# A change to a kernel

A Trainium2 kernel in Tile. Each change is traced through the code before it is run; then its result is given, and at the end why.

## The inputs

From the reference program:

~~~python
D_MODEL = 1024
BATCH = 1
SEQ = 256
DEPTH = 2
N_MIXERS = 2
N_A_LAYERS = (DEPTH + 1) // 2
N_B_LAYERS = DEPTH // 2
CHUNK = 128
GATE_WIDTH = D_MODEL
GATE_GROUPS = 8
GATE_GROUP_DIM = GATE_WIDTH // GATE_GROUPS
WINDOW_DILATIONS = ((128, 1), (512, 4), (2048, 16))
N_DIL_GROUPS = len(WINDOW_DILATIONS)
ATT_HEADS = 8
HEAD_DIM = 64
ATT_WIDTH = ATT_HEADS * HEAD_DIM
N_BUCKETS = 32
MAX_EXACT = N_BUCKETS // 2
REL_MAX_DISTANCE = max(w for w, _ in WINDOW_DILATIONS)
D_FF = 4 * D_MODEL
EPS = 1e-6
NEG_INF = -1e30
CHUNK_2 = 64
POOL_WINDOWS = (2, 4, 8, 16)
N_POOL_GROUPS = len(POOL_WINDOWS)
POOL_GROUP_DIM = D_MODEL // N_POOL_GROUPS
CONV_WIDTH = 3
D_FF_2 = ((8 * D_MODEL // 3 + 255) // 256) * 256
N_SUB = 3
N_MOD = 3
RMS_EPS = 1e-6
N_POOL_LAYERS = (DEPTH + 1) // 2
N_CONV_LAYERS = DEPTH // 2
_drawn_inputs = setup_inputs
def setup_inputs(seed=0):
    out = dict(first_inputs(seed))
    for name, value in second_inputs(seed + 1).items():
        if name != "x":
            out[name + "_2"] = value
    return out
def setup_inputs(seed=0):
    import zlib
    import numpy as np
    out = dict(_drawn_inputs(seed))
    spreads = {}
    factors = {'a_ln_b': 4.474}
    for name, (base, spread) in spreads.items():
        noise = np.random.default_rng([zlib.crc32(name.encode()), seed]).standard_normal(out[name].shape)
        drawn = base * np.exp(spread * noise) if base else spread * noise
        out[name] = __import__('jax').numpy.asarray(drawn.astype(out[name].dtype))
    for name, factor in factors.items():
        out[name] = (out[name] * factor).astype(out[name].dtype)
    return out
~~~

## The kernel

This version passes the check below. Parts that the changes do not touch are left out, as marked.

~~~python
import math
from contextlib import ExitStack
import numpy as np
import concourse.bass as bass
import concourse.tile as tile
from concourse import mybir
from concourse.masks import make_identity
from concourse._compat import with_exitstack
F32 = mybir.dt.float32
F32R = mybir.dt.float32r
AF = mybir.ActivationFunctionType
ALU = mybir.AluOpType
AX = mybir.AxisListType
PSUM = bass.MemoryType.PSUM
P = 128
T = 256
D = 1024
KD = D // P
EPS = 1e-6
NEG = -1e30
# ... lines 21 to 42 stand in the diff
        for kind, j in self.events:
            if kind == "h":
                o += [(up, l * self.n + u) for u in range(self.head)]
            elif kind == "u":
                o.append((up, l * self.n + j))
            elif kind in "dr":
                while got * 2 < (j + 1) * self.per:
# ... lines 50 to 52 left out
MLP = Plan(16, 2, 2, 3, 3)
GLU = Plan(22, 1, 2, 3, 6)
# ... lines 55 to 57 left out
def two_blocks(ctx: ExitStack, tc: tile.TileContext, a, out):
    nc = tc.nc
    V, S, G, PE = nc.vector, nc.scalar, nc.gpsimd, nc.tensor
    keep = ctx.enter_context(tc.tile_pool(name="keep", bufs=1))
    wraw = ctx.enter_context(tc.tile_pool(name="wraw", bufs=RAW))
# ... lines 63 to 70 stand in the diff
    ps_w = ctx.enter_context(tc.tile_pool(name="ps_w", bufs=4, space=PSUM))
    dram = ctx.enter_context(tc.tile_pool(name="dram", bufs=1, space=bass.MemoryType.DRAM))
    def bank_a():
        return ps_a.tile([P, 512], F32, tag="acc", name="acc")
    def bank_w():
        return ps_w.tile([P, 512], F32, tag="wk", name="wk")
    def acc_banks():
        return [[bank_a() for _ in range(2)] for _ in range(2)]
    x = keep.tile([P, 2, D], F32, name="x")
    for t in range(2):
        nc.sync.dma_start(x[:, t, :], a["x"][t * P:(t + 1) * P, :])
    vecs = keep.tile([P, N_VEC, KD], F32, name="vecs")
# ... lines 83 to 94 stand in the diff
    S.activation(cond, vecs[:, V_C, :], AF.Silu)
    order = []
    def add(name, first, n):
        order.extend((name, first + u) for u in range(n))
    add("a_in", 0, 8)
    add("a_out", 0, 4)
    order.extend(MLP.order("w_up", "w_down", 0))
# ... lines 102 to 116 left out
    merged = []
# ... lines 118 to 126 left out
    st = {"load": 0, "done": 0, "used": 0, "split": 0, "live": 0}
    raws, ready, mods, ada_acc = {}, {}, {}, {}
    later = []
    def load_to(n):
        while st["load"] < min(n, len(merged)):
            i = st["load"]
            _, name, idx = merged[i]
            r = wraw.tile([P, UNIT], F32, tag="raw", name="raw")
            r = r[:, :a[name].shape[2]]
# ... lines 136 to 173 stand in the diff
            for h in range(2):
                n = r.shape[1] // 2
                hi = whi_p.tile([P, HALF], F32R, tag="whi", name="whi")[:, :n]
                lo = wlo_p.tile([P, HALF], F32R, tag="wlo", name="wlo")[:, :n]
                part = r[:, h * n:(h + 1) * n]
                S.activation(hi, part, AF.Copy)
                V.tensor_tensor(lo, part, hi.bitcast(F32), op=ALU.subtract)
                w.append((hi, lo))
            ready[st["split"]] = w
            st["split"] += 1
            st["live"] += 2
            return
        v, part = divmod(idx, 4)
        if part == 0:
            acc = adap.tile([P, D], F32, tag="acc", name="ada_acc")
            G.memset(acc, 0.0)
            S.dma_start(acc[0:1, :], a["ada_b"][v:v + 1, :])
            ada_acc[v] = acc
        acc = ada_acc[v]
        for k in range(2):
            c = part * 2 + k
# ... lines 195 to 201 stand in the diff
        while st["split"] <= u or (st["split"] < min(u + 1 + ahead, len(order)) and st["live"] + 2 <= HALVES):
            load_to(st["done"] + RAW)
            process(st["done"])
            st["done"] += 1
        assert st["live"] <= HALVES
        st["used"] += 1
        return ready.pop(u)
    def used(halves=2):
        st["live"] -= halves
    load_to(RAW)
    def spread(ap):
# ... lines 213 to 226 stand in the diff
        G.tensor_tensor(y, ms, mhalf, op=ALU.pow)
        z = sm.tile([P, 1], F32, tag="z", name="z")
        V.scalar_tensor_tensor(z, y, ms, y, op0=ALU.mult, op1=ALU.mult)
        V.tensor_scalar(z, z, -0.5, 1.5, op0=ALU.mult, op1=ALU.add)
# ... lines 231 to 288 stand in the diff
        return hi[:, at:at + 256], lo[:, at:at + 256]
    def up_unit(w, bank=bank_w):
        b = bank()
        for c in range(2):
            ps = b[:, c * T:(c + 1) * T]
            cs = slice(c * P, (c + 1) * P)
            for k in range(KD):
                hi, lo = cols(w, k)
                PE.matmul(ps, lhsT=hi[:, cs], rhs=hT_hi[:, k, :], start=(k == 0), stop=False)
                PE.matmul(ps, lhsT=hi[:, cs], rhs=hT_lo[:, k, :], start=False, stop=False)
                PE.matmul(ps, lhsT=lo[:, cs], rhs=hT_hi[:, k, :], start=False, stop=(k == KD - 1))
        used()
        return b
    class Head:
        def __init__(self, pool, name, first, n):
            self.pool, self.n = pool, n
# ... lines 305 to 313 stand in the diff
                if u % 2 == 0:
                    out_.append(bank_a())
                o = out_[-1][:, (u % 2) * 256:(u % 2 + 1) * 256]
                ks = slice(t * P, (t + 1) * P)
                for k in range(KD):
                    hi, lo = cols(w, k)
                    PE.matmul(o, lhsT=hT_hi[:, k, ks], rhs=hi, start=(k == 0), stop=False)
                    PE.matmul(o, lhsT=hT_hi[:, k, ks], rhs=lo, start=False, stop=False)
# ... lines 322 to 328 stand in the diff
                for i, b in enumerate(self.tiles[t]):
# ... lines 330 to 343 stand in the diff
            for n, o in enumerate(outs):
                PE.matmul(o, lhsT=hi, rhs=w[wi][:, n * width:(n + 1) * width], start=(start and wi == 0), stop=False)
        for n, o in enumerate(outs):
            PE.matmul(o, lhsT=lo, rhs=w[0][:, n * width:(n + 1) * width], start=False, stop=stop)
    def down(acc, items, first, last):
        n_i = len(items)
        for t in range(2):
            for n in range(2):
                cs = slice(n * 512, (n + 1) * 512)
                for i, (lhs, w) in enumerate(items):
# ... lines 354 to 375 stand in the diff
        def items(c):
            out_ = []
            for lhs in parts.pop(c):
                i = len_done[0]
                len_done[0] += 1
                if i // 2 not in dn_w:
                    dn_w[i // 2] = weights(dn, l * plan.n_dn + i // 2)
                out_.append((lhs, dn_w[i // 2][i % 2]))
            return out_
        len_done = [0]
        rest = []
        for kind, j in plan.events:
            if kind == "h":
                head = Head(pool, up, l * plan.n, plan.head)
# ... lines 390 to 407 stand in the diff
        V.memset(rb[32:33, :], NEG)
        S.dma_start(rb[0:32, :], a["rel_bias"])
        oh = pr.tile([33, 3, LINE], F32, name="oh")
        S.dma_start(oh, a["onehot"])
        for g in range(3):
            b = bank_w()
            PE.matmul(b[:8, :LINE], lhsT=rb[:, g * 8:(g + 1) * 8], rhs=oh[:, g, :], start=True, stop=True)
            ln = pr.tile([8, LINE], F32, tag="ln", name="ln")
            V.tensor_copy(ln, b[:8, :LINE])
            S.dma_start(line[g * 8:(g + 1) * 8, :], ln)
    with tc.tile_pool(name="mixa", bufs=1) as pa, tc.tile_pool(name="mixa2", bufs=2) as pa2:
# ... lines 419 to 429 stand in the diff
                    k = u * 2 + i
                    ks = slice(t * P, (t + 1) * P)
# ... lines 432 to 438 stand in the diff
            for n in range(2):
                S.activation(v[:, t, n * 512:(n + 1) * 512], acc[t][n], AF.Gelu, accum_out=s2[:, n:n + 1])
            mu = sm.tile([P, 1], F32, tag="mu", name="mu")
            V.tensor_scalar(mu, s2[:, 0:1], s2[:, 1:2], 1.0 / D, op0=ALU.add, op1=ALU.mult)
            V.tensor_scalar(v[:, t, :], v[:, t, :], mu, None, op0=ALU.subtract)
            r = rstd(v[:, t, :])
            scaled(v[:, t, :], v[:, t, :], r)
# ... lines 446 to 451 left out
        acc = acc_banks()
        bs3 = bs.rearrange("p (g t) -> p g t", g=KD)
        for c in range(KD):
            b = bank_w()
            for t in range(2):
                PE.matmul(b[:, t * P:(t + 1) * P], lhsT=v[:, t, c * P:(c + 1) * P], rhs=wsT[:, c, :], start=True, stop=True)
            g = pa2.tile([P, T], F32, tag="g", name="g")
            for t in range(2):
                V.tensor_tensor(g[:, t * P:(t + 1) * P], b[:, t * P:(t + 1) * P], bs3[:, c, :], op=ALU.add)
            V.tensor_tensor(g, g, uT[:, c, :], op=ALU.mult)
            split3(hT_hi[:, c, :], hT_lo[:, c, :], g)
        w = [z for u in range(4) for z in weights("a_out", u)]
# ... lines 464 to 472 stand in the diff
                V.tensor_tensor(r, r, r, op=ALU.mult)
                hi = pf.tile([P, 512], F32R, tag="hi", name="hi")
# ... lines 475 to 488 stand in the diff
                S.activation(v[:, t, 2 * i:2 * i + n, 0:256], b[:, :n * 256].rearrange("p (g c) -> p g c", g=n), AF.Copy)
        def v_pair(i):
            o = [bank_a() for _ in range(2)]
            for u in range(2):
                w = weights("qkv_v2", i * 2 + u)
                for k in range(u * 4, u * 4 + 4):
                    hi, lo = w[(k % 4) // 2]
                    cs = slice((k % 2) * 384, (k % 2 + 1) * 384)
# ... lines 497 to 500 left out
            at = 256 + i * P
            for t in range(2):
                S.activation(v[:, t, :, at:at + P], o[t][:, :384].rearrange("p (g c) -> p g c", g=3), AF.Copy)
        o_hi = pb.tile([P, 4, T], F32R, name="o_hi")
        o_lo = pb.tile([P, 4, T], F32R, name="o_lo")
        bias_t, qk, prob = {}, {}, {}
        def load_bias(h):
            t_ = bc.tile([P, 3, T], F32, tag="bc", name="bias")
# ... lines 509 to 511 left out
            bias_t[h] = t_
        def project(i):
            b = up_unit(weights("qkv_qk", i), bank_a)
            z = pb2.tile([P, 2, T], F32, tag="qk", name="qk", bufs=6)
# ... lines 516 to 521 stand in the diff
            bias = bias_t.pop(h)
            r0 = slice((h % 2) * 64, (h % 2) * 64 + 64)
            z = [qk[h // 2 * 3 + g] for g in range(3)]
            prob[h] = []
            for t in range(2):
                nk = (t + 1) * P
# ... lines 528 to 534 stand in the diff
                        PE.matmul(b[:, g * P:(g + 1) * P], lhsT=z[g][r0, 0, 0:P], rhs=z[g][r0, 1, 0:P], start=True, stop=True)
                    V.scalar_tensor_tensor(L, b[:, :384].rearrange("p (g k) -> p g k", g=3), 0.125, bias[:, :, P:T], op0=ALU.mult, op1=ALU.add)
                else:
                    for g in range(2):
                        PE.matmul(b[:, g * T:(g + 1) * T], lhsT=z[g][r0, 0, P:T], rhs=z[g][r0, 1, :], start=True, stop=True)
                    b2 = bank_w()
                    PE.matmul(b2[:, :T], lhsT=z[2][r0, 0, P:T], rhs=z[2][r0, 1, :], start=True, stop=True)
# ... lines 542 to 546 left out
                den = sm.tile([P, 1], F32, tag="den", name="den")
                S.activation(Lf, Lf, AF.Exp, bias=mx, scale=1.0, accum_out=den)
                V.reciprocal(den, den)
                V.tensor_scalar(Lf, Lf, den, None, op0=ALU.mult)
                prob[h].append(L)
        def values(h, oT):
            r0 = slice((h % 2) * 64, (h % 2) * 64 + 64)
            p0, p1 = prob.pop(h)
            pT = []
            for g in range(3):
                b = bank_w()
# ... lines 558 to 564 stand in the diff
                    S.activation(pT[g], b[:, :384], AF.Copy)
            for g in range(3):
                PE.matmul(oT[r0, 0:T], lhsT=v[:, 0, g, h * 64:(h + 1) * 64], rhs=pT[g][:, 0:T], start=(g == 0), stop=False)
            for g in range(3):
                PE.matmul(oT[r0, P:T], lhsT=v[:, 1, g, h * 64:(h + 1) * 64], rhs=pT[g][:, T:384], start=False, stop=(g == 2))
        load_bias(0)
        for i in range(3):
            project(i)
        w, items = [], []
        for hp in range(4):
            scores(2 * hp)
            scores(2 * hp + 1)
            if hp < 3:
                for i in range(3):
                    project(hp * 3 + 3 + i)
            if hp == 1:
                v_pair(0)
            elif hp == 3:
                v_pair(1)
                w = [z for u in range(2) for z in weights("b_out", u)]
                acc = acc_banks()
                items = [((o_hi[:, c, :], o_lo[:, c, :]), w[c]) for c in range(4)]
                down(acc, items[0:1], True, False)
# ... lines 588 to 609 stand in the diff
                S.activation(s, b[:, 0:T], AF.Silu)
                V.tensor_tensor(s, b[:, T:2 * T], s, op=ALU.mult)
                hi = pf.tile([P, T], F32R, tag="hi", name="hi")
# ... lines 613 to 621 stand in the diff
        acc = []
        def work(t):
            if t == 0:
# ... lines 625 to 630 stand in the diff
                    sh, nx = 1 << i, levels[g][i]
                    at = max(lo_, sh)
                    V.tensor_tensor(nx[:, :, at:hi_], cur[:, :, at:hi_], cur[:, :, at - sh:hi_ - sh], op=ALU.add)
                    if t == 0:
                        S.activation(nx[:, :, :sh], cur[:, :, :sh], AF.Copy)
                    cur = nx
                m = pf.tile([P, 2, P], F32, tag="m", name="m")
                V.scalar_tensor_tensor(m, cur[:, :, lo_:hi_], 1.0 / (2 << g), src[:, :, lo_:hi_], op0=ALU.mult, op1=ALU.subtract)
                if t == 0:
                    n = 16
                    V.tensor_tensor(m[:, :, :n], cur[:, :, :n], inv[:, g:g + 1, :].to_broadcast([P, 2, n]), op=ALU.mult)
                    V.tensor_tensor(m[:, :, :n], m[:, :, :n], src[:, :, :n], op=ALU.subtract)
                hi = pf.tile([P, 2, P], F32R, tag="mhi", name="mhi")
                lo = pf.tile([P, 2, P], F32R, tag="mlo", name="mlo")
                split3(hi, lo, m)
                o = acc[t][g // 2][:, (g % 2) * T:(g % 2 + 1) * T]
                for i in range(2):
# ... lines 648 to 665 stand in the diff
            bw.extend([b[:, 0:T], b[:, T:2 * T]])
            while len(bw) >= 3:
                c = len(parts)
                cg, vv, bg = bw[:3]
                del bw[:3]
                cs = pf.tile([P, T], F32, tag="cs", name="cs")
                S.activation(cs, cg, AF.Copy)
                uu = pf.tile([P, T], F32, tag="uu", name="uu")
                V.tensor_tensor(uu, vv, cs, op=ALU.mult)
                cv = pf.tile([P, T], F32, tag="cv", name="cv")
                V.tensor_scalar(cv, uu, vecs[:, V_CONV + 2, c:c + 1], None, op0=ALU.mult)
                V.scalar_tensor_tensor(cv[:, 1:], uu[:, :T - 1], vecs[:, V_CONV + 1, c:c + 1], cv[:, 1:], op0=ALU.mult, op1=ALU.add)
                V.scalar_tensor_tensor(cv[:, 2:], uu[:, :T - 2], vecs[:, V_CONV, c:c + 1], cv[:, 2:], op0=ALU.mult, op1=ALU.add)
                V.tensor_tensor(cv, bg, cv, op=ALU.mult)
                hi = pf.tile([P, T], F32R, tag="chi", name="chi", bufs=KD)
# ... lines 681 to 726 stand in the diff
    return min(31, 16 + int(math.log(max(d, 1) / 16) / math.log(2048 / 16) * 16))
def _onehot():
    oh = np.zeros((33, 3, LINE), np.float32)
    for g, (window, dil) in enumerate(WINDOW_DILATIONS):
# ... lines 731 to 737 left out
def _inv_cnt():
    pos = np.arange(1, 17, dtype=np.float32)
    return np.concatenate([np.float32(1.0) / np.minimum(pos, np.float32(w)) for w in (2, 4, 8, 16)])[None, :]
def _pack(i):
    def cols(w):
        n = w.shape[1] // 256
        return w.reshape(KD, P, n, 256).transpose(2, 1, 0, 3).reshape(n, P, UNIT)
    def rws(w):
# ... lines 746 to 753 stand in the diff
    o["ln_b"] = i["a_ln_b"].reshape(1, D)
    o["b_s"] = i["a_b_s"].reshape(1, D)
    o["w_s"] = i["a_w_s"][0].transpose(2, 0, 1)
# ... lines 757 to 798 left out
~~~

## The check

Each version is built for the chip and then run in the instruction-level simulator with its race detector on. The run must end, and the outputs must be finite and agree with the reference within bounds. A version can fail by a data race, a semaphore race, a deadlock, NaN or inf, wrong values, a read of memory that it has not written, or a refusal by the build. The simulator fills memory that was never written with NaN and refuses most reads of bytes that still belong to an earlier tile. Tile gives a tile its slot at its first write; tiles of one tag take their slots in the order in which the code first writes them, while other ready work may be reordered; a deadlock over slots is found when the kernel is built.

## Change 1, to the kernel above

~~~diff
--- before.py
+++ after.py
@@ -21,22 +21,26 @@
 UNIT = 2048
 HALF = 1024
 NF2 = 22
-V_MIX, V_MLP, V_N2, V_CONV, V_C, V_POOL = 0, 2, 4, 10, 13, 14
-N_VEC = 15
+V_CONV, V_C = 0, 3
+N_VEC = 4
 WINDOW_DILATIONS = ((128, 1), (512, 4), (2048, 16))
 LINE = 384
 class Plan:
     def __init__(self, n, per, lag, head, tail):
         self.n, self.per, self.head = n, per, head
         self.n_dn = n * per // 2
-        ev = [("h", 0), ("u", head), ("x", 0)]
+        ev = [("h", 0)]
         at = 0
-        for j in range(head + 1, n + lag):
-            if j < n:
-                ev.append(("u", j))
-            while at <= j - lag:
-                ev.append(("d" if at < n - tail else "r", at))
-                at += 1
+        for i in range(n - head):
+            ev.append(("u", head + i))
+            if i < head:
+                ev.append(("x", i))
+            goal = i if i < head else head + i - lag + 1
+            for _ in range(2):
+                if at < min(goal, n - tail):
+                    ev.append(("d", at))
+                    at += 1
+        ev += [("d" if c < n - tail else "r", c) for c in range(at, n)]
         self.events = ev
     def order(self, up, dn, l):
         o, got = [], 0
@@ -63,8 +67,8 @@
     whi_p = ctx.enter_context(tc.tile_pool(name="whi", bufs=HALVES))
     wlo_p = ctx.enter_context(tc.tile_pool(name="wlo", bufs=HALVES))
     adap = ctx.enter_context(tc.tile_pool(name="adap", bufs=2))
-    modp = ctx.enter_context(tc.tile_pool(name="modp", bufs=6))
-    bc = ctx.enter_context(tc.tile_pool(name="bc", bufs=2))
+    modp = ctx.enter_context(tc.tile_pool(name="modp", bufs=2))
+    bc = ctx.enter_context(tc.tile_pool(name="bc", bufs=3))
     sm = ctx.enter_context(tc.tile_pool(name="sm", bufs=4))
     nrm = ctx.enter_context(tc.tile_pool(name="nrm", bufs=1))
     ps_a = ctx.enter_context(tc.tile_pool(name="ps_a", bufs=4, space=PSUM))
@@ -83,12 +87,16 @@
     S.dma_start(vecs, a["vecs"])
     ident = keep.tile([P, P], F32, name="ident")
     make_identity(nc, ident)
-    ones = keep.tile([P, 1], F32, name="ones")
-    V.memset(ones, 1.0)
+    pick = keep.tile([P, KD, KD], F32R, name="pick")
+    pick32 = keep.tile([P, KD, KD], F32, name="pick32")
+    V.memset(pick32, 0.0)
+    for k in range(KD):
+        V.memset(pick32[:, k, k:k + 1], 1.0)
+    V.tensor_copy(pick, pick32)
     mhalf = keep.tile([P, 1], F32, name="mhalf")
     V.memset(mhalf, -0.5)
     warm = keep.tile([P, 1], F32, name="warm")
-    G.tensor_tensor(warm, ones, mhalf, op=ALU.pow)
+    G.tensor_tensor(warm, pick32[:, 0, 0:1], mhalf, op=ALU.pow)
     hT_hi = keep.tile([P, KD, T], F32R, name="hT_hi")
     hT_lo = keep.tile([P, KD, T], F32R, name="hT_lo")
     cond = keep.tile([P, KD], F32, name="cond")
@@ -136,38 +144,33 @@
             nc.sync.dma_start(r, a[name][idx])
             raws[i] = r
             st["load"] += 1
-    def finish_vec(v, acc):
+    def finish_vec(v, acc, hi, lo):
         l, j = divmod(v, 9)
         sub, kind = divmod(j, 3)
-        b = bank_w()
-        for k in range(KD):
-            PE.matmul(b[:, k:k + 1], lhsT=acc[:, k * P:(k + 1) * P], rhs=ones, start=True, stop=True)
-        m = modp.tile([P, KD], F32, tag=("shift", "scale", "gate")[kind], name="mod")
-        if kind == 0:
-            V.tensor_copy(m, b[:, :KD])
-        elif kind == 1:
-            V.scalar_tensor_tensor(m, b[:, :KD], 1.0, vecs[:, V_N2 + l * 3 + sub, :], op0=ALU.add, op1=ALU.mult)
+        b = bank_w()[:KD, :P]
+        for i, z in enumerate((hi, lo)):
+            for k in range(KD):
+                PE.matmul(b, lhsT=pick[:, k, :], rhs=z[:, k * P:(k + 1) * P], start=(i == 0 and k == 0), stop=(i == 1 and k == KD - 1))
+        used(1)
+        m = modp.tile([KD, P], F32, tag="mod", name="mod")
+        if kind == 1 or v == 5:
+            g = modp.tile([KD, P], F32, tag="g", name="g")
+            S.dma_start(g, a["norm_g"][l * 3 + sub] if kind == 1 else a["pool_scale"])
+            if kind == 1:
+                V.scalar_tensor_tensor(m, b, 1.0, g, op0=ALU.add, op1=ALU.mult)
+            else:
+                V.tensor_tensor(m, b, g, op=ALU.mult)
         else:
-            if l == 0 and sub == 1:
-                V.tensor_tensor(m, b[:, :KD], vecs[:, V_POOL, :], op=ALU.mult)
-            else:
-                V.tensor_scalar(m, b[:, :KD], 0.5 if sub != 1 else 1.0, None, op0=ALU.mult)
-            later.append(lambda: finish_gate(v, m))
-            return
-        mods[v] = m
-    def finish_gate(v, m):
-        b = bank_w()
-        PE.transpose(b[:KD, :P], m, ident)
-        row = modp.tile([KD, P], F32, tag="row", name="row", bufs=2)
-        V.tensor_copy(row, b[:KD, :P])
-        g = dram.tile([KD, P], F32, name=f"gate{v}")
-        S.dma_start(g, row)
-        mods[v] = g.rearrange("(o k) p -> o (k p)", o=1)
-    def process(i):
-        kind, name, idx = merged[i]
+            V.tensor_scalar(m, b, 0.5 if kind == 2 and sub != 1 else 1.0, None, op0=ALU.mult)
+        d = dram.tile([KD, P], F32, name=f"mod{v}")
+        S.dma_start(d, m)
+        mods[v] = d.rearrange("(o k) p -> o (k p)", o=1)
+    def flush():
         todo, later[:] = list(later), []
         for f in todo:
             f()
+    def process(i):
+        kind, name, idx = merged[i]
         r = raws.pop(i)
         if kind == "w":
             w = []
@@ -195,7 +198,11 @@
             V.scalar_tensor_tensor(acc, r[:, k * D:(k + 1) * D], cond[:, c:c + 1], acc, op0=ALU.mult, op1=ALU.add)
         if part == 3:
             acc = ada_acc.pop(v)
-            later.append(lambda: finish_vec(v, acc))
+            hi = whi_p.tile([P, HALF], F32R, tag="whi", name="whi")
+            lo = wlo_p.tile([P, HALF], F32R, tag="wlo", name="wlo")
+            st["live"] += 1
+            split3(hi, lo, acc)
+            later.append(lambda: finish_vec(v, acc, hi, lo))
     def weights(name, idx, ahead=AHEAD):
         u = st["used"]
         assert order[u] == (name, idx), (order[u], name, idx)
@@ -213,14 +220,18 @@
         t_ = bc.tile([P, D], F32, tag="bc", name="bc")
         nc.sync.dma_start(t_, ap.to_broadcast([P, D]))
         return t_
+    def of(name, i):
+        return lambda: spread(a[name][i:i + 1, :])
     def split3(hi, lo, val):
         S.activation(hi, val, AF.Copy)
         V.tensor_tensor(lo, val, hi.bitcast(F32), op=ALU.subtract)
-    def rstd(src):
+    def rstd(src, meanwhile=None):
         ss = sm.tile([P, 2], F32, tag="ss", name="ss")
         for n in range(2):
             sq = nrm.tile([P, 512], F32, tag="half", name="sq", bufs=2)
             S.activation(sq, src[:, n * 512:(n + 1) * 512], AF.Square, scale=1.0 / 32.0, accum_out=ss[:, n:n + 1])
+        if meanwhile:
+            meanwhile()
         ms = sm.tile([P, 1], F32, tag="ms", name="ms")
         V.tensor_scalar(ms, ss[:, 0:1], EPS, ss[:, 1:2], op0=ALU.add, op1=ALU.add)
         y = sm.tile([P, 1], F32, tag="y", name="y")
@@ -231,58 +242,70 @@
         return y, z
     def scaled(out, src, r):
         V.tensor_scalar(out, src, r[0], r[1], op0=ALU.mult, op1=ALU.mult)
-    def wide(ap):
-        return ap.unsqueeze(2).to_broadcast([P, 4, P])
     def tok(ap, t):
         return ap[:, t * P:(t + 1) * P]
     class Norm:
-        def __init__(self, finish, gain, shift=None):
-            self.finish, self.gain, self.shift, self.val = finish, gain, shift, None
-            self.xn = {}
-        def a(self, t):
-            self.finish(t)
-            if callable(self.gain):
-                self.gain, self.shift = self.gain()
-            r = rstd(x[:, t, :])
-            xn = nrm.tile([P, D], F32, tag="xn", name="xn")
+        def __init__(self, add, add_row, gain, shift=None):
+            self.add, self.val, self.xn = add, None, {}
+            self.of = (add_row, gain, shift)
+        def load(self):
+            self.row, self.gain, self.shift = (z() if z else None for z in self.of)
+        def a(self, t, acc):
+            self.add(t, acc, self.row)
+            xn = nrm.tile([P, D], F32, tag="xn", name="xn", bufs=2)
+            r = rstd(x[:, t, :], lambda: V.tensor_tensor(xn, x[:, t, :], self.gain, op=ALU.mult))
+            if self.shift is not None:
+                rr = sm.tile([P, 1], F32, tag="r", name="r")
+                V.tensor_tensor(rr, r[0], r[1], op=ALU.mult)
             for n in range(2):
-                scaled(xn[:, n * 512:(n + 1) * 512], x[:, t, n * 512:(n + 1) * 512], r)
+                cs = slice(n * 512, (n + 1) * 512)
+                if self.shift is None:
+                    scaled(xn[:, cs], xn[:, cs], r)
+                else:
+                    V.scalar_tensor_tensor(xn[:, cs], xn[:, cs], rr, self.shift[:, cs], op0=ALU.mult, op1=ALU.add)
             self.xn[t] = xn
         def b(self, t):
             xn = self.xn.pop(t)
             ts_ = slice(t * P, (t + 1) * P)
-            gain, shift = self.gain, self.shift
-            vals = []
             for q in range(2):
                 b = bank_w()
                 for k in range(4):
                     c = q * 4 + k
                     PE.transpose(b[:, k * P:(k + 1) * P], xn[:, c * P:(c + 1) * P], ident)
                 cs = slice(q * 4, q * 4 + 4)
+                b = b.rearrange("p (k t) -> p k t", k=4)
                 if self.val is None:
-                    val = nrm.tile([P, 4, P], F32, tag="half", name="val", bufs=2)
+                    split3(hT_hi[:, cs, ts_], hT_lo[:, cs, ts_], b)
                 else:
-                    val = self.val[:, cs, ts_]
-                if shift is not None and q == 1:
-                    for k in range(4):
-                        c = 4 + k
-                        S.activation(val[:, k, :], b[:, k * P:(k + 1) * P], AF.Identity, scale=gain[:, c:c + 1], bias=shift[:, c:c + 1])
-                else:
-                    V.tensor_tensor(val, b.rearrange("p (k t) -> p k t", k=4), wide(gain[:, cs]), op=ALU.mult)
-                    if shift is not None:
-                        V.tensor_tensor(val, val, wide(shift[:, cs]), op=ALU.add)
-                vals.append(val)
-            if self.val is None:
-                for q, val in enumerate(vals):
-                    cs = slice(q * 4, q * 4 + 4)
-                    split3(hT_hi[:, cs, ts_], hT_lo[:, cs, ts_], val)
+                    S.activation(self.val[:, cs, ts_], b, AF.Copy)
     def enter(norm, work):
-        norm.a(0)
+        parts = list(work(0))
+        for p in parts[:-1]:
+            p()
+        norm.b(1)
+        parts[-1]()
+        for p in work(1):
+            p()
+    def leave(acc, items, norm):
+        steps = [[], []]
+        n_i = len(items)
+        for t in range(2):
+            for n in range(2):
+                for i in range(n_i):
+                    steps[t].append((t, n, i))
+        def emit(todo):
+            for t, n, i in todo:
+                lhs, w = items[i]
+                cs = slice(n * 512, (n + 1) * 512)
+                rows([acc[t][n]], (tok(lhs[0], t), tok(lhs[1], t)), (w[0][:, cs], w[1][:, cs]), False, i == n_i - 1)
+        at = len(steps[1]) * 2 // 3
+        emit(steps[0])
+        norm.a(0, acc)
+        emit(steps[1][:at])
         norm.b(0)
-        norm.a(1)
-        work(0)
-        norm.b(1)
-        work(1)
+        emit(steps[1][at:])
+        norm.a(1, acc)
+        used(n_i)
     def cols(w, k):
         hi, lo = w[k // 4]
         at = (k % 4) * 256
@@ -305,9 +328,9 @@
             self.get = lambda u: weights(name, first + u, 0)
             self.w, self.tiles = [], []
         def mm(self, t):
-            o = None
             out_ = []
-            for u in range(self.n):
+            self.tiles.append(out_)
+            def unit(u):
                 if t == 0:
                     self.w.append(self.get(u))
                 w = self.w[u]
@@ -322,7 +345,8 @@
                     PE.matmul(o, lhsT=hT_lo[:, k, ks], rhs=hi, start=False, stop=(k == KD - 1))
                 if t == 1:
                     used()
-            self.tiles.append(out_)
+            for u in range(self.n):
+                yield lambda u=u: unit(u)
         def store(self):
             for t in range(2):
                 s = self.pool.tile([P, self.n * 256], F32, tag="head", name="head", bufs=2)
@@ -330,14 +354,13 @@
                     n = min(512, self.n * 256 - i * 512)
                     S.activation(s[:, i * 512:i * 512 + n], b[:, :n], AF.Copy)
                 self.tiles[t] = s
-        def banks(self):
-            for u in range(self.n):
-                b = bank_w()
-                for c in range(2):
-                    for t in range(2):
-                        at = c * T + t * P
-                        PE.transpose(b[:, at:at + P], self.tiles[t][:, u * 256 + c * P:u * 256 + (c + 1) * P], ident)
-                yield b
+        def bank(self, u):
+            b = bank_w()
+            for c in range(2):
+                for t in range(2):
+                    at = c * T + t * P
+                    PE.transpose(b[:, at:at + P], self.tiles[t][:, u * 256 + c * P:u * 256 + (c + 1) * P], ident)
+            return b
     def rows(outs, lhs, w, start, stop, width=512):
         hi, lo = lhs
         for wi in (0, 1):
@@ -354,22 +377,20 @@
                     rows([acc[t][n]], (tok(lhs[0], t), tok(lhs[1], t)), (w[0][:, cs], w[1][:, cs]),
                          first and i == 0, last and i == n_i - 1)
         used(n_i)
-    def add_x(t, accs):
+    def add_x(t, acc, row):
         for n in range(2):
             xs = x[:, t, n * 512:(n + 1) * 512]
-            V.tensor_tensor(xs, accs[n], xs, op=ALU.add)
-    def add_gated(t, accs, gate):
+            V.tensor_tensor(xs, acc[t][n], xs, op=ALU.add)
+    def add_gated(t, acc, gate):
         for n in range(2):
             cs = slice(n * 512, (n + 1) * 512)
             y = nrm.tile([P, 512], F32, tag="half", name="gy", bufs=2)
-            V.tensor_tensor(y, accs[n], gate[:, cs], op=ALU.mult)
+            V.tensor_tensor(y, acc[t][n], gate[:, cs], op=ALU.mult)
             V.tensor_tensor(x[:, t, cs], y, x[:, t, cs], op=ALU.add)
     def mirror(ap):
         p0, (step, _) = ap.ap
         return bass.AP(ap.tensor, ap.offset + step * (P - 1), [p0, (step * P, 2), (-step, P)])
-    def gain_of(v):
-        return vecs[:, v, :]
-    def ffn(plan, up, dn, l, act, norm, pool):
+    def ffn(plan, up, dn, l, act, norm, nxt, pool):
         acc = []
         parts, dn_w = {}, {}
         first = [True]
@@ -390,18 +411,18 @@
                 enter(norm, head.mm)
                 head.store()
                 acc = acc_banks()
+                nxt.load()
             elif kind == "x":
-                for u, b in enumerate(head.banks()):
-                    parts[u] = act(b)
+                parts[j] = act(head.bank(j))
             elif kind == "u":
                 parts[j] = act(up_unit(weights(up, l * plan.n + j)))
+                flush()
             elif kind == "d":
                 down(acc, items(j), first[0], False)
                 first[0] = False
             else:
                 rest += items(j)
-        down(acc, rest, False, True)
-        return acc
+        leave(acc, rest, nxt)
     line = dram.tile([24, LINE], F32, name="line")
     with tc.tile_pool(name="rel", bufs=1) as pr:
         rb = pr.tile([33, 24], F32, name="rb")
@@ -419,11 +440,17 @@
         wsT = pa.tile([P, KD, P], F32, name="wsT")
         S.dma_start(wsT, a["w_s"])
         G.affine_select(out=wsT, in_=wsT, pattern=[[0, KD], [1, P]], compare_op=ALU.is_ge, fill=0.0, base=0, channel_multiplier=-1)
-        lng, lnb, bs = (spread(a[n]) for n in ("ln_g", "ln_b", "b_s"))
+        norm = Norm(lambda t, acc, row: None, None, of("mix_norm_g", 0))
+        nxt = Norm(add_x, None, of("mlp_norm_g", 0))
+        norm.load()
+        lng, lnb = spread(a["ln_g"]), spread(a["ln_b"])
+        norm.a(0, None)
+        norm.b(0)
+        norm.a(1, None)
         acc = acc_banks()
         vw = []
         def gate_rows(t):
-            for u in range(4):
+            def unit(u):
                 if t == 0:
                     vw.append(weights("a_in", u))
                 for i in range(2):
@@ -432,7 +459,11 @@
                     rows(acc[t], (hT_hi[:, k, ks], hT_lo[:, k, ks]), vw[u][i], k == 0, k == KD - 1)
                 if t == 1:
                     used()
-        enter(Norm(lambda t: None, gain_of(V_MIX)), gate_rows)
+            for u in range(4):
+                yield lambda u=u: unit(u)
+        enter(norm, gate_rows)
+        bs = spread(a["b_s"])
+        nxt.load()
         v = pa.tile([P, 2, D], F32, name="v")
         for t in range(2):
             s2 = sm.tile([P, 2], F32, tag="s2", name="s2")
@@ -464,9 +495,9 @@
         items = [((hT_hi[:, c, :], hT_lo[:, c, :]), w[c]) for c in range(KD)]
         for c in range(4):
             down(acc, items[c:c + 1], c == 0, False)
-        down(acc, items[4:], False, True)
-    def mlp(l, norm):
-        with tc.tile_pool(name="mlp", bufs=3) as pf:
+        leave(acc, items[4:], nxt)
+    def mlp(l, norm, nxt):
+        with tc.tile_pool(name="mlp", bufs=4) as pf:
             def act(b):
                 r = pf.tile([P, 512], F32, tag="r", name="relu", bufs=2)
                 S.activation(r, b, AF.Relu)
@@ -475,14 +506,15 @@
                 lo = pf.tile([P, 512], F32R, tag="lo", name="lo")
                 split3(hi, lo, r)
                 return [(hi[:, i * T:(i + 1) * T], lo[:, i * T:(i + 1) * T]) for i in range(2)]
-            return ffn(MLP, "w_up", "w_down", l, act, norm, pf)
-    def adder(acc):
-        return lambda t: add_x(t, acc[t])
-    acc = mlp(0, Norm(adder(acc), gain_of(V_MLP)))
+            ffn(MLP, "w_up", "w_down", l, act, norm, nxt, pf)
+    norm, nxt = nxt, Norm(add_x, None, of("mix_norm_g", 1))
+    mlp(0, norm, nxt)
+    norm, nxt = nxt, Norm(add_x, None, of("mlp_norm_g", 1))
     with tc.tile_pool(name="att", bufs=1) as pb, tc.tile_pool(name="att2", bufs=2) as pb2:
         v = pb.tile([P, 2, 3, 512], F32, name="vv")
         head = Head(pb, "qkv_v", 0, 3)
-        enter(Norm(adder(acc), gain_of(V_MIX + 1)), head.mm)
+        enter(norm, head.mm)
+        nxt.load()
         for t in range(2):
             for i, b in enumerate(head.tiles[t]):
                 n = 2 if i == 0 else 1
@@ -516,6 +548,7 @@
             S.activation(mirror(z[:, 0, :]), b[:, 0:T].rearrange("p (h t) -> p h t", h=2), AF.Copy)
             S.activation(z[:, 1, :], b[:, T:2 * T], AF.Copy)
             qk[i] = z
+            flush()
         def scores(h):
             if h < 7:
                 load_bias(h + 1)
@@ -528,7 +561,7 @@
                 if t == 0:
                     L = nrm.tile([P, 3, nk], F32, tag="half", name="L0", bufs=2)
                 else:
-                    L = pb2.tile([P, 3, nk], F32, tag="L1", name="L1")
+                    L = nrm.tile([P, 3, nk], F32, tag="xn", name="L1", bufs=2)
                 b = bank_w()
                 if t == 0:
                     for g in range(3):
@@ -558,7 +591,7 @@
                 PE.transpose(b[:, 0:P], p0[:, g, :], ident)
                 PE.transpose(b[:, P:2 * P], p1[:, g, 0:P], ident)
                 PE.transpose(b[:, 2 * P:3 * P], p1[:, g, P:T], ident)
-                pT.append(pb2.tile([P, 384], F32, tag="pT", name="pT", bufs=3))
+                pT.append(pb2.tile([P, 384], F32, tag="pT", name="pT", bufs=2))
                 if g == 1:
                     V.tensor_copy(pT[g], b[:, :384])
                 else:
@@ -588,22 +621,38 @@
             oT = bank_w()
             for hh in range(2):
                 values(2 * hp + hh, oT)
-            of = nrm.tile([P, T], F32, tag="half", name="of", bufs=2)
-            S.activation(mirror(of), oT[:, :T].rearrange("p (h t) -> p h t", h=2), AF.Copy)
-            split3(o_hi[:, hp, :], o_lo[:, hp, :], of)
-        down(acc, items[1:], False, True)
-    acc = mlp(1, Norm(adder(acc), gain_of(V_MLP + 1)))
-    def mod_of(l, sub):
-        v = l * 9 + sub * 3
-        return lambda: (mods[v + 1], mods[v])
-    def gated(acc, v):
-        gate = []
-        def f(t):
-            if t == 0:
-                gate.append(spread(mods[v]))
-            add_gated(t, acc[t], gate[0])
-        return f
-    def swiglu(l, i, norm):
+            ot = nrm.tile([P, T], F32, tag="half", name="ot", bufs=2)
+            S.activation(mirror(ot), oT[:, :T].rearrange("p (h t) -> p h t", h=2), AF.Copy)
+            split3(o_hi[:, hp, :], o_lo[:, hp, :], ot)
+        leave(acc, items[1:], nxt)
+    def mod(l, sub, kind):
+        return lambda: spread(mods[l * 9 + sub * 3 + kind])
+    def mod_norm(l, sub, add, row):
+        return Norm(add, row, mod(l, sub, 1), mod(l, sub, 0))
+    def join(t, acc, fin):
+        add_x(t, acc, None)
+        xn = nrm.tile([P, D], F32, tag="xn", name="xn", bufs=2)
+        r = rstd(x[:, t, :], lambda: V.tensor_tensor(xn, x[:, t, :], fin, op=ALU.mult))
+        for n in range(2):
+            cs = slice(n * 512, (n + 1) * 512)
+            scaled(x[:, t, cs], xn[:, cs], r)
+    class Final:
+        def load(self):
+            self.gate, self.fin = mod(1, 2, 2)(), spread(a["final_g"])
+        def a(self, t, acc):
+            add_gated(t, acc, self.gate)
+            xn = nrm.tile([P, D], F32, tag="xn", name="xn", bufs=2)
+            r = rstd(x[:, t, :], lambda: V.tensor_tensor(xn, x[:, t, :], self.fin, op=ALU.mult))
+            for n in range(2):
+                cs = slice(n * 512, (n + 1) * 512)
+                scaled(xn[:, cs], xn[:, cs], r)
+                nc.sync.dma_start(out[t * P:(t + 1) * P, cs], xn[:, cs])
+        def b(self, t):
+            pass
+    norm, nxt = nxt, mod_norm(0, 0, join, of("final_norm_g", 0))
+    mlp(1, norm, nxt)
+    norm = nxt
+    def swiglu(l, i, norm, nxt):
         with tc.tile_pool(name="glu", bufs=6) as pf:
             def act(b):
                 s = pf.tile([P, T], F32, tag="s", name="silu", bufs=2)
@@ -613,9 +662,9 @@
                 lo = pf.tile([P, T], F32R, tag="lo", name="lo")
                 split3(hi, lo, s)
                 return [(hi, lo)]
-            return ffn(GLU, "ffn_in", "ffn_out", l * 2 + i, act, norm, pf)
-    def pool_mixer(norm, pf, inv):
-        norm.val = pf.tile([P, KD, T], F32, tag="val", name="val", bufs=1)
+            ffn(GLU, "ffn_in", "ffn_out", l * 2 + i, act, norm, nxt, pf)
+    def pool_mixer(norm, nxt, pf):
+        nxt.load()
         hT = norm.val
         w = weights("pool_w", 0)
         levels = [[pf.tile([P, 2, T], F32, tag=f"win{g}{i}", name="win", bufs=1) for i in range(g + 1)] for g in range(4)]
@@ -625,6 +674,8 @@
                 acc.extend(acc_banks())
             lo_, hi_ = t * P, (t + 1) * P
             for g in range(4):
+                if t == 0 and g == 2:
+                    norm.b(1)
                 src = hT[:, 2 * g:2 * g + 2, :]
                 cur = src
                 for i in range(g + 1):
@@ -648,18 +699,17 @@
                     j = g * 2 + i
                     at = (j % 4) * T
                     rows([o], (hi[:, i, :], lo[:, i, :]), tuple(z[:, at:at + T] for z in w[j // 4]), i == 0, i == 1, width=T)
-        norm.a(0)
-        norm.b(0)
-        norm.a(1)
-        norm.b(1)
         work(0)
+        nxt.a(0, acc)
         work(1)
+        nxt.b(0)
+        nxt.a(1, acc)
         used()
-        return acc
-    def conv_mixer(norm, pf):
+    def conv_mixer(norm, nxt, pf):
         head = Head(pf, "conv_in", 0, 3)
         enter(norm, head.mm)
         head.store()
+        nxt.load()
         bw, parts = [], []
         acc = acc_banks()
         def step(b):
@@ -681,46 +731,34 @@
                 lo = pf.tile([P, T], F32R, tag="clo", name="clo", bufs=KD)
                 split3(hi, lo, cv)
                 parts.append((hi, lo))
-        nxt = up_unit(weights("conv_in", 3))
-        for b in head.banks():
+        ahead = [up_unit(weights("conv_in", 3))]
+        for u in range(3):
+            step(head.bank(u))
+            if u < 2:
+                ahead.append(up_unit(weights("conv_in", 4 + u)))
+        for b in ahead:
             step(b)
-        step(nxt)
-        for u in range(4, 12):
+        for u in range(6, 12):
             step(up_unit(weights("conv_in", u)))
         w = [z for u in range(4) for z in weights("conv_out", u)]
         items = [(parts[c], w[c]) for c in range(KD)]
         for c in range(4):
             down(acc, items[c:c + 1], c == 0, False)
-        down(acc, items[4:], False, True)
-        return acc
-    fin1 = spread(a["final_norm_g"])
-    prev = acc
-    def join(t):
-        add_x(t, prev[t])
-        r = rstd(x[:, t, :])
-        scaled(x[:, t, :], x[:, t, :], r)
-        V.tensor_tensor(x[:, t, :], x[:, t, :], fin1, op=ALU.mult)
+        leave(acc, items[4:], nxt)
     inv = keep.tile([P, 4, 16], F32, name="inv")
     S.dma_start(inv, a["inv_cnt"].to_broadcast([P, 64]).rearrange("p (g t) -> p g t", g=4))
-    finish = join
     for l in range(2):
-        acc = swiglu(l, 0, Norm(finish, mod_of(l, 0)))
-        finish = gated(acc, l * 9 + 2)
-        with tc.tile_pool(name="mix2", bufs=2) as pf:
-            norm = Norm(finish, mod_of(l, 1))
-            acc = pool_mixer(norm, pf, inv) if l == 0 else conv_mixer(norm, pf)
-        finish = gated(acc, l * 9 + 5)
-        acc = swiglu(l, 1, Norm(finish, mod_of(l, 2)))
-        finish = gated(acc, l * 9 + 8)
-    fin2 = spread(a["final_g"])
-    for t in range(2):
-        finish(t)
-        r = rstd(x[:, t, :])
-        for n in range(2):
-            cs = slice(n * 512, (n + 1) * 512)
-            scaled(x[:, t, cs], x[:, t, cs], r)
-            V.tensor_tensor(x[:, t, cs], x[:, t, cs], fin2[:, cs], op=ALU.mult)
-            nc.sync.dma_start(out[t * P:(t + 1) * P, cs], x[:, t, cs])
+        with tc.tile_pool(name="mixv", bufs=1) as pv:
+            nxt = mod_norm(l, 1, add_gated, mod(l, 0, 2))
+            if l == 0:
+                nxt.val = pv.tile([P, KD, T], F32, name="val")
+            swiglu(l, 0, norm, nxt)
+            norm, nxt = nxt, mod_norm(l, 2, add_gated, mod(l, 1, 2))
+            with tc.tile_pool(name="mix2", bufs=2) as pf:
+                (pool_mixer if l == 0 else conv_mixer)(norm, nxt, pf)
+        norm, nxt = nxt, mod_norm(1, 0, add_gated, mod(0, 2, 2)) if l == 0 else Final()
+        swiglu(l, 1, norm, nxt)
+        norm = nxt
 def _bucket(d):
     if d < 16:
         return d
@@ -746,8 +784,11 @@
         n = w.shape[0] // 256
         return w.reshape(n, 2, P, D).transpose(0, 2, 1, 3).reshape(n, P, UNIT)
     o = {"x": i["x"].reshape(T, D)}
-    v = np.concatenate([i["mix_norm_g"], i["mlp_norm_g"], i["norm_g_2"].reshape(6, D), i["conv_w_2"].reshape(3, D), i["c_2"].reshape(1, D), i["pool_scale_2"].reshape(1, D)])
+    v = np.concatenate([i["conv_w_2"].reshape(3, D), i["c_2"].reshape(1, D)])
     o["vecs"] = v.reshape(N_VEC, KD, P).transpose(2, 0, 1)
+    o["mix_norm_g"], o["mlp_norm_g"] = i["mix_norm_g"], i["mlp_norm_g"]
+    o["norm_g"] = i["norm_g_2"].reshape(6, KD, P)
+    o["pool_scale"] = i["pool_scale_2"].reshape(KD, P)
     o["final_norm_g"] = i["final_norm_g"].reshape(1, D)
     o["final_g"] = i["final_g_2"].reshape(1, D)
     o["ln_g"] = i["a_ln_g"].reshape(1, D)
~~~

### Trace

1. The hunks in order.
- Constants and `Plan`: `vecs` columns are cut to 4; the event order of "u", "x", "d", "r" changes.
- Pools: `modp` bufs 6→2, `bc` bufs 2→3.
- Setup: `pick` (F32R) and `pick32` replace `ones`.
- `finish_vec`/`flush`: a modulation row comes from 16 matmuls into `b[:8,:128]`, then goes to DRAM; flushing moves out of `process`.
- `process`: the ada accumulator is split into `whi`/`wlo` tiles, with `live` +1.
- `Norm`, `enter`, `leave`, `Head.mm`, `Head.bank`: tag `xn` gets two slots, gains come through `bc`, and normalization moves into the previous block's tail.
- `ffn`, mixer a, `mlp` (bufs 3→4): use the new interfaces.
- Attention: `L1` moves to tag `xn`, `pT` bufs 3→2, `of` becomes `ot`, and `flush` goes into `project`.
- Tail: `join`, `Final`, pool and conv mixers, the layer loop with `mixv`, and host arrays `norm_g`, `pool_scale`, `mix_norm_g`, `mlp_norm_g`.

2. `Plan` for MLP (16, 2, 2, 3, 3). i=0: u3, x0. i=1: u4, x1, d0. i=2: u5, x2, d1. i=3: u6, d2, d3. i=4: u7, d4, d5. i=5: u8, d6. i=11: u14, d12. i=12: u15. Then r13 to r15. Every d reads a chunk already produced. Is `mlp` bufs=4 enough? At x2 the live `hi` tiles would be u3, u4, x1, u5 and x2, which is five. The first write of x2 waits for x1, which d1 releases, and d1 needs nothing from x2, so the scheduler can run d1 first. This is a stall and not a cycle.

3. `Plan` for GLU (22, 1, 2, 3, 6). The last trips are u18 to u21 with no d, leaving chunks 16 to 21, which is six tiles against bufs=6. `leave` then takes them with start False, and `down` with `first[0]` has already opened all four banks.

4. `finish_vec`. `pick[:, k, :]` has ones only in column k, so row k of `b` is the partition sum of `z[:, k*128:(k+1)*128]`. The first matmul alone has start, and the output is one [8,128] region. Row-major [8,128] matches channel k*128+p, and `norm_g` is reshaped to (6, KD, P) accordingly. v=5 is layer 0, sub 1, gate, as in the old branch. Values agree.

5. When do `mods` exist? `flush` runs in "u" events and in `project`, while `nxt.load()` reads `mods[0]` and `mods[1]` at the "h" event of `mlp(1)`. The merge order that places the ada units is left out, as is the value of `HALVES`, so neither the key nor the `live` assertion can be settled here.

6. `bc` with 3 slots. Mixer a: gain, `lng`, `lnb` make three; `bs` takes the gain's slot after `norm.a(1, None)`, and the next gain waits for `lng`/`lnb`, whose last reads do not depend on it. Attention: the gain plus bias h and bias h+1 make three. Later blocks: row, gain and shift make three, and the previous three die at `norm.a(1, acc)`. It fits.

7. `leave` and `hT`. In mixer a the items' lhs are `hT_hi[:, c, :]`, while `norm.b(0)` writes columns 0:128 between the pieces of `steps[1]`. Those pieces read columns 128:256 through `tok(.., 1)`, and the t=0 reads are emitted earlier, with the hazard tracked by Tile. No value is lost.

8. `xn` with 2 slots. `join` adds a temporary beside `Norm.a`'s tile: two at most, since `b(0)` pops the first before `a(1)`. In attention, `scores(2hp)` and `scores(2hp+1)` hold two `L1` tiles (3 KiB in a 4 KiB slot) until `values` for the pair; the earlier `xn[1]` went in `enter`. Two suffice.

9. `pT` with 2 slots. `values` does, for g in 0..2, `pT.append(pb2.tile([P, 384], F32, tag="pT", name="pT", bufs=2))` and then writes the tile. pT[0] takes slot 0 and pT[1] takes slot 1. pT[2]'s first write needs pT[0] or pT[1] released.

10. Who are the readers of pT[0]? The first loop is `PE.matmul(oT[r0, 0:T], ... rhs=pT[g][:, 0:T], start=(g == 0), stop=False)`. The second is `PE.matmul(oT[r0, P:T], ... rhs=pT[g][:, T:384], start=False, ...)`. So pT[0] and pT[1] are each read once in each loop, and neither can be released before its second-loop read.

11. Could the scheduler move the second-loop read of pT[0] ahead, as it moved d1 in step 2? Its output is `oT[r0, 128:256]`. The first-loop matmul for g=2 writes `oT[r0, 0:256]`, covering those same columns, and it stands earlier in the code. Tile's write-after-write tracking therefore keeps the second loop in order behind first-loop g=2. That matmul reads pT[2], and pT[2] has no slot.

12. The ring is pT[2]'s write → slot of pT[0] or pT[1] → second-loop matmul → first-loop g=2 matmul → pT[2]'s write. Nothing else can free a slot: only `values` uses tag `pT`, and the first call, `values(0, oT)` at hp=0, already closes the ring. With bufs=3 in the passing version each tile had its own slot, so the ring was open there.

13. Remaining places. `pool_mixer` calls `norm.b(1)` at g==2 before `work(1)` reads tokens 128:256. `Head.mm` binds `u=u` in its lambdas. In `Final.a`, `xn` is written before the output DMA reads it. Space: attention gains about 8 KiB from `bc` and `xn` and gives back 7.5 KiB from `L1` and `pT`; the full total cannot be formed.

14. Weighing: the only certain fault is the `pT` ring. It does not depend on timing, since three tiles must coexist in two slots. The `mods` and `live` questions rest on unprinted lines. The forecast is that scheduling at build finds the slot deadlock in the first `values` call.

Verdict before the run: it deadlocks (chance of passing: 4 in 100).

### Result

The version deadlocked.

~~~text
DeadlockException: Deadlock detected!
Tile g_6818 (needed by I-6819, InstDMACopy from kernel.py::158) is waiting for a slot of tag 'g' (without tag= or offset=, a tile's tag is its name) of pool 'modp' (bufs=2); all of that tag's slots are held by g_3777, g_5125.
Tile bias_3597 (needed by I-3598, InstDMACopy from kernel.py::543) is waiting for a slot of tag 'bc' of pool 'bc' (bufs=3); all of that tag's slots are held by bc_3004, bias_3290, bias_3567.
Tile pT_3531 (needed by I-3532, InstActivation from kernel.py::598) is waiting for a slot of tag 'pT' (without tag= or offset=, a tile's tag is its name) of pool 'att2' (bufs=2); all of that tag's slots are held by pT_3519, pT_3525.
Tile wk_3551 (needed by I-3552, InstMatmult from kernel.py::591) is waiting for a slot of tag 'wk' (without tag= or offset=, a tile's tag is its name) of pool 'ps_w' (bufs=4); all of that tag's slots are held by wk_3514, wk_3527, wk_3539, wk_3545.
Tile qk_4095 (needed by I-4096, InstActivation from kernel.py::548) is waiting for a slot of tag 'qk' (without tag= or offset=, a tile's tag is its name) of pool 'att2' (bufs=6); all of that tag's slots are held by qk_3383, qk_3445, qk_3511, qk_3686, qk_3756, qk_3841.
Tile ada_acc_5656 (needed by I-5657, InstMemset from kernel.py::192) is waiting for a slot of tag 'acc' of pool 'adap' (bufs=2); all of that tag's slots are held by ada_acc_4664, ada_acc_5244.
Tile whi_4675 (needed by I-4677, InstActivation from kernel.py::182) is waiting for a slot of tag 'whi' (without tag= or offset=, a tile's tag is its name) of pool 'whi' (bufs=11); all of that tag's slots are held by whi_3693, whi_4343, whi_4347, whi_4377, whi_4381, whi_4415, whi_4421, whi_4425, whi_4431, whi_4435, whi_4671.
Tile raw_4804 (needed by I-4805, InstDMACopy from kernel.py::144) is waiting for a slot of tag 'raw' (without tag= or offset=, a tile's tag is its name) of pool 'wraw' (bufs=3); all of that tag's slots are held by raw_4429, raw_4662, raw_4794.
[cut]
~~~

## Trying a fix

Steps 9 to 12 found it: `pT_3531` is pT[2] of `values(0, oT)`, and `pT_3519` and `pT_3525` are pT[0] and pT[1]. Consuming each `pT[g]` fully inside its own iteration frees a slot while keeping `bufs=2`; the printed list is cut.

~~~diff
--- before.py
+++ after.py
@@ -597,7 +597,5 @@
                 else:
                     S.activation(pT[g], b[:, :384], AF.Copy)
-            for g in range(3):
                 PE.matmul(oT[r0, 0:T], lhsT=v[:, 0, g, h * 64:(h + 1) * 64], rhs=pT[g][:, 0:T], start=(g == 0), stop=False)
-            for g in range(3):
                 PE.matmul(oT[r0, P:T], lhsT=v[:, 1, g, h * 64:(h + 1) * 64], rhs=pT[g][:, T:384], start=False, stop=(g == 2))
         load_bias(0)
~~~

Both reads of pT[0] now precede pT[2]'s write, so two slots suffice and no space is added. The one `start=True` matmul still opens all of `oT[r0, 0:T]`, and only the order of sums in columns 128:256 changes. The other printed waits appear downstream of attention. The main risk is a second fault hidden so far, such as tight `wk` slots in `conv_mixer`, where an early `cs` copy must free a bank. Chance of passing: 85 in 100.

The patched version passed the check.

The pass confirms the `pT` ring and that no second deadlock stood behind it; the patched version was not run on a chip. The patch cures the fault and keeps `bufs=2`. In code order it gives up the run of a head's nine transposes ahead of its products. The forecast's "downstream of attention" is wrong for `bias_3597`, `wk_3551` and `qk_4095`, which are waits inside attention.

## Why change 1 failed

A tag with two slots can serve three tiles only if the last read of one of the first two can run before the third is written. The rule comes from slot allocation; here the write order that Tile keeps on the overlapping columns of `oT` rules out such an early last read. Before the change, `bufs=3` protected these loops: each tile of a head had its own slot.

On a chip. The build stops while the instructions are being ordered, so no program exists and nothing reaches a chip.

The trace in hindsight. Steps 9 to 12 decided it, and they hold. A recount gives the same `Plan` trips with lag 2 (d4 and d5 at i=4, d12 at i=11), six GLU chunks left for `leave`, and 8 KiB against 7.5 KiB in attention.

Step 5 rested on left-out lines: the merge order and `HALVES`. The message gives 11 slots for `whi`; the patched version, with those lines unchanged, passes, so the `mods` key and the `live` assertion hold there. The stall of step 2 and the unsummed space of step 13 close the same way.

To carry over. When a change cuts a tag's `bufs`, count the tiles that must be live at once, each from its first write to its last read; where two loops over those tiles accumulate into overlapping PSUM columns, a last read in the second loop comes after every tile of the first loop is written.
